# A change to a kernel

A Trainium2 kernel in raw Bass. Each change is traced through the code before it is run; then its result is given, and at the end why.

## The inputs

From the reference program:

~~~python
D_MODEL = 1024
BATCH = 1
SEQ = 1024
DEPTH = 2
DEC_BATCH = 8
DEC_SEQ = 1
PAST_LEN = 1024
PAGE_SIZE = 128
HEAD_DIM = 64
N_ATT_HEADS = 8
N_KV_HEADS = 2
GQA = N_ATT_HEADS // N_KV_HEADS
IDX_HEADS = 4
IDX_DIM = 64
TOPK_MAX = 256
CONV_WIDTH = 3
CONV_CH = 512
RWKV_HEADS = 8
RWKV_DIM = RWKV_HEADS * HEAD_DIM
LORA_W = 64
LORA_A = 64
LORA_G = 128
GN_EPS = 64e-5
CMP_BLOCK = 32
SEL_BLOCK = 64
CMP_PER_SEL = SEL_BLOCK // CMP_BLOCK
N_SEL_BLOCKS = 8
WINDOW = 512
N_BUCKETS = 32
MAX_DISTANCE = 128
N_EXPERTS = 16
N_GROUPS = 4
EXPERTS_PER_GROUP = N_EXPERTS // N_GROUPS
TOP_K = 2
D_EXPERT = 512
ROUTE_BLOCK = 128
Q_BLOCK = 128
N_EVEN = (DEPTH + 1) // 2
N_ODD = DEPTH // 2
RMS_EPS = 1e-6
NEG = -1e30
FORCE = 1e9
A_Q = N_ATT_HEADS * HEAD_DIM
A_KV = 2 * N_KV_HEADS * HEAD_DIM
MIX_WIDTH = A_Q + CONV_CH
EVEN_SPLITS = (A_Q, A_KV, IDX_HEADS * IDX_DIM, IDX_DIM, IDX_HEADS, CONV_CH, CONV_CH, CONV_CH)
C_SPLITS = (RWKV_DIM, RWKV_DIM, RWKV_DIM, LORA_W, LORA_A, LORA_G)
~~~

The reference program's inputs, by name, type and shape:

~~~text
x_prompt: float32 [1, 1024, 1024]
x_sample: float32 [8, 1, 1024]
c_prompt: float32 [1, 1024]
c_sample: float32 [8, 1024]
page_table: int32 [8, 8]
cache_a_kv: float32 [1, 80, 128, 2, 2, 64]
cache_a_kidx: float32 [1, 80, 128, 64]
state_b_conv: float32 [1, 8, 2, 512]
state_c_wkv: float32 [1, 8, 8, 64, 64]
state_c_shift: float32 [1, 8, 1792]
cache_d_cmp: float32 [1, 80, 128, 2, 2, 64]
cache_d_slc: float32 [1, 80, 128, 2, 2, 64]
cache_d_win: float32 [1, 8, 512, 2, 2, 64]
rel_bias: float32 [32, 8]
w_router: float32 [1024, 16]
b_router: float32 [16]
w_ada: float32 [2, 1024, 6144]
b_ada: float32 [2, 6144]
g_norm_mix: float32 [2, 1024]
g_norm_ffn: float32 [2, 1024]
w_expert_gate: float32 [2, 16, 1024, 512]
w_expert_up: float32 [2, 16, 1024, 512]
w_expert_down: float32 [2, 16, 512, 1024]
e_w_in: float32 [1, 1024, 2628]
e_w_out: float32 [1, 1024, 1024]
a_q_norm: float32 [1, 64]
a_k_norm: float32 [1, 64]
b_conv_w: float32 [1, 3, 512]
b_conv_b: float32 [1, 512]
o_w_in: float32 [1, 1024, 3096]
o_w_out: float32 [1, 1024, 1024]
c_mu: float32 [1, 1792]
c_w0: float32 [1, 512]
c_w_up: float32 [1, 64, 512]
c_a0: float32 [1, 512]
c_a_up: float32 [1, 64, 512]
c_g_up: float32 [1, 128, 512]
c_k_k: float32 [1, 512]
c_k_a: float32 [1, 512]
c_r_k: float32 [1, 8, 64]
c_ln_w: float32 [1, 512]
c_ln_b: float32 [1, 512]
d_q_norm: float32 [1, 64]
d_k_norm: float32 [1, 3, 64]
d_cmp_pe: float32 [1, 2, 32, 64]
d_cmp_w: float32 [1, 2, 2048, 64]
~~~

## The kernel

This version passes the check below. Parts that the changes do not touch are left out, as marked.

~~~python
import itertools
from contextlib import ExitStack
import numpy as np
import concourse.bass as bass
from concourse import mybir
F32 = mybir.dt.float32
U32 = mybir.dt.uint32
I32 = mybir.dt.int32
ALU = mybir.AluOpType
ACT = mybir.ActivationFunctionType
AX = mybir.AxisListType
P = 128
D = 1024
SEQ = 1024
DEPTH = 2
NB = 8
TILES = SEQ // P
TOK = SEQ + NB
KC = D // P
# ... lines 20 to 23 left out
PAST = 1024
# ... lines 25 to 29 left out
IDXH = 4
# ... lines 31 to 37 left out
NCMP = SEQ // CMP
# ... lines 39 to 66 left out
def signals(nc, ctx, names):
    return [ctx.enter_context(nc.semaphore(n)) for n in names.split()]
def tile_of(nc, ctx, name, shape, dt=F32):
    return ctx.enter_context(nc.sbuf_tensor(name, shape, dt, allow_name_mangling=True))
def bank_of(nc, ctx, name, shape):
    return ctx.enter_context(nc.psum_tensor(name, shape, F32, allow_name_mangling=True))
def clear_signals(nc, sems, pool_dma=()):
    for s in pool_dma:
        nc.gpsimd.dma_reset(range(s.num, s.num + 1))
    for s in sems:
        nc.gpsimd.sem_clear(s)
    nc.all_engine_barrier()
class InOrder:
    def __init__(self, eng):
        self.eng = eng
        self.count = {}
# ... lines 83 to 96 left out
def stage_constants(nc, G):
    with ExitStack() as c:
        lead = tile_of(nc, c, "lead_rows", [LEAD, P_ODD])
        zeroed, made, stored, started = signals(nc, c, "zeroed ident_made lead_stored x_loaded")
        with nc.Block() as block:
            @block.gpsimd
            def _(pool):
                pool.memset(G["ident"][:, :], 0.0).then_inc(zeroed, 1)
                pool.memset(G["ones"][:, :], 1.0).then_inc(zeroed, 1)
                pool.memset(lead[:, :], 0.0).then_inc(zeroed, 1)
                pool.wait_ge(zeroed, 3)
                pool.affine_select(out=G["ident"][:, :], in_=G["ident"][:, :], compare_op=ALU.not_equal,
                                   fill=1.0, base=0, pattern=[[-1, P]], channel_multiplier=1).then_inc(made, 1)
                pool.wait_ge(made, 1)
            @block.sync
            def _(sp):
# ... lines 113 to 118 left out
                sp.dma_start(G["z_even"][0:LEAD, :], lead[:, 0:P_EVEN])\
                  .then_inc(stored, 16)
                sp.dma_start(G["z_odd"][0:LEAD, :], lead[:, 0:P_ODD])\
                  .then_inc(stored, 16)
                sp.wait_ge(stored, 32)
                sp.wait_ge(started, 48)
        clear_signals(nc, [zeroed, made, stored, started])
ADA_RING = 4
ADA_Q = 32
ADA_COLS = 512
ADA_CHUNKS = DEPTH * 6 * D // ADA_COLS
ADA_GROUP = 4
NROW = 1 + NB
class BiasTables:
    CUTS = [(a, min(a + 512, OH_W)) for a in range(0, OH_W, 512)]
    ROW_CUTS = ((0, 512), (512, 1024), (1024, 1025))
    def __init__(self, nc, c):
# ... lines 136 to 144 left out
        self.near = tile_of(nc, c, "near_made", [P, NH, 2 * P])
# ... lines 146 to 149 left out
        self.sems = signals(nc, c, "tables_loaded table_made line_summed line_copied line_stored wins_loaded zeroed "
# ... lines 151 to 173 left out
    def store_banks(self, sp, G):
        sp.wait_ge(self.cols_copied, len(self.groups))
        sp.dma_start(G["near_d"], self.near[:, :, :]).then_inc(self.banks_stored, 16)
        sp.dma_start(G["cmp_bias_d"], self.cmp[:, :, :]).then_inc(self.banks_stored, 16)
        sp.wait_ge(self.row_copied, 3)
        sp.dma_start(G["row_bias_d"], self.rows[:, :]).then_inc(self.banks_stored, 16)
# ... lines 180 to 228 left out
        for h in range(NH):
            last = pe.matmul(self.win_ps[0][:, h * 64:(h + 1) * 64], self.cwin[:, h, :], self.turn[0:64, 64:P],
                             start=True, stop=True)
        last.then_inc(self.cols_summed, 1)
# ... lines 233 to 240 stand in the diff
        part = [tile_of(nc, c, f"mod_part{i}", [P, ADA_COLS]) for i in range(2)]
        B = BiasTables(nc, c)
        ct_ps = bank_of(nc, c, "cT_ps", [P, KC, NROW])
        part_ps = [bank_of(nc, c, f"mod_part_ps{i}", [P, ADA_COLS]) for i in range(2)]
        sum_ps = [bank_of(nc, c, f"mod_ps{i}", [NROW, ADA_COLS]) for i in range(2)]
        sems = signals(nc, c, "w0 w1 w2 w3 b_loaded0 b_loaded1 mod_stored0 mod_stored1 c_loaded silu_done cT_transposed "
                              "cT_cleared cT_ready fold_made parts_summed part_copied mod_summed mod_ready")
        w_loaded, b_loaded, mod_stored = sems[0:4], sems[4:6], sems[6:8]
        (c_loaded, silu_done, cT_transposed, cT_cleared, cT_ready, fold_made, parts_summed, part_copied, mod_summed,
         mod_ready) = sems[8:]
        def columns(q):
            layer, at = divmod(q * ADA_COLS, 6 * D)
            return layer, slice(at, at + ADA_COLS)
        def group_columns(j):
            layer, at = divmod(j * ADA_GROUP * ADA_COLS, 6 * D)
            return layer, slice(at, at + ADA_GROUP * ADA_COLS)
        with nc.Block() as block:
            @block.sync
            def _(sp):
# ... lines 260 to 266 stand in the diff
                            sp.wait_ge(mod_ready, (j - 1) * ADA_GROUP)
                        layer, cols = group_columns(j)
                        sp.dma_start(bias[j % 2][:, :], G["b_ada"][layer, cols].partition_broadcast(NROW))\
                          .then_inc(b_loaded[j % 2], 16)
                    if q >= ADA_RING:
                        sp.wait_ge(parts_summed, q - ADA_RING + 1)
                    layer, cols = columns(q)
                    sp.dma_start(w[q % ADA_RING][:, :, :], G["w_ada"][layer].rearrange("(k p) n -> p k n", p=P)[:, :, cols])\
                      .then_inc(w_loaded[q % ADA_RING], 16)
                    if q == ADA_RING - 1:
# ... lines 277 to 284 stand in the diff
                B.gpsimd(pool)
            @block.scalar
            def _(act):
                act.wait_ge(c_loaded, 32)
                act.activation(c_sb[:, :], c_sb[:, :], ACT.Silu).then_inc(silu_done, 1)
                def store(j):
# ... lines 291 to 306 stand in the diff
                pe.wait_ge(silu_done, 1)
                for k in range(KC):
                    last = pe.transpose(ct_ps[:, k, :], c_sb[:, k * P:(k + 1) * P], G["ident"][0:NROW, 0:NROW])
                last.then_inc(cT_transposed, 1)
                B.sum_lines(pe)
                pe.wait_ge(cT_ready, 1)
                pe.wait_ge(fold_made, 4)
                def fold_parts(q):
                    pe.wait_ge(part_copied, q + 1)
                    if q >= 2:
# ... lines 317 to 323 stand in the diff
                    for k in range(KC):
                        strip = slice(k % 4 * ADA_Q, (k % 4 + 1) * ADA_Q)
                        last = pe.matmul(part_ps[q % 2][strip, :], cT[:, k, :], w[q % ADA_RING][:, k, :],
                                         start=(k < 4), stop=(k >= 4))
                    last.then_inc(parts_summed, 1)
                    if q:
# ... lines 330 to 336 stand in the diff
                dve.wait_ge(cT_cleared, 1)
                dve.wait_ge(cT_transposed, 1)
                dve.tensor_copy(cT[:, :, 0:NROW], ct_ps[:, :, :]).then_inc(cT_ready, 1)
                dve.tensor_copy(fold[:, :], G["ident"][:, 0:NROW]).then_inc(fold_made, 1)
                for g in range(1, 4):
                    dve.wait_ge(fold_made, g)
                    dve.tensor_tensor(fold[:, :], fold[:, :], G["ident"][:, g * ADA_Q:g * ADA_Q + NROW], ALU.add)\
# ... lines 344 to 350 stand in the diff
                        if j >= 2:
                            dve.wait_ge(mod_stored[j % 2], 16 * (j // 2))
                    dve.wait_ge(mod_summed, q + 1)
                    dve.tensor_tensor(m_sb[j % 2][:, at], sum_ps[q % 2][:, :], bias[j % 2][:, at], ALU.add)\
                       .then_inc(mod_ready, 1)
# ... lines 356 to 361 stand in the diff
    NM = TILES + 1
    with ExitStack() as c:
        gain = tile_of(nc, c, "gain_b", [P, D])
        amp = tile_of(nc, c, "amp_b", [P, 2, D])
        shift = tile_of(nc, c, "shift_b", [P, 2, D])
        h = [tile_of(nc, c, f"h_tile{i}", [P, D]) for i in range(RING)]
        junk = [tile_of(nc, c, f"sq_rows{i}", [P, D]) for i in range(2)]
        ss = tile_of(nc, c, "h_ss", [P, 4, NM])
        hT_ps = [bank_of(nc, c, f"hT_ps{i}", [P, KC, P]) for i in range(RING)]
        names = "gain_loaded shift_loaded ss_filled amp_made squares_summed mean_made rms_made rstd_made h_scaled h_made " \
                "h_transposed copied h_stored0 h_stored1 h_stored2"
        sems = signals(nc, c, names)
        (gain_loaded, shift_loaded, ss_filled, amp_made, squares_summed, mean_made, rms_made, rstd_made, h_scaled, h_made,
         h_transposed, copied), h_stored = sems[0:12], sems[12:]
        def rows_of(t):
            return (P, 0) if t < TILES else (NB, 1)
        def trio(g):
            return slice(g * TRIO, (g + 1) * TRIO)
        with nc.Block() as block:
            @block.sync
            def _(sp):
                sp.dma_start(gain[:, :], gain_dram.partition_broadcast(P)).then_inc(gain_loaded, 16)
                for j, dst, sem in ((first + 1, amp, gain_loaded), (first, shift, shift_loaded)):
                    cols = slice(j * D, (j + 1) * D)
                    sp.dma_start(dst[:, 0, :], G["mod"][0, layer, cols].partition_broadcast(P)).then_inc(sem, 16)
                    sp.dma_start(dst[0:NB, 1, :], G["mod"][1:1 + NB, layer, cols]).then_inc(sem, 16)
# ... lines 388 to 392 left out
                if rows_dram is not None:
                    for t in range(NM):
                        rows, _ = rows_of(t)
                        sp.wait_ge(h_made, t + 1)
                        sp.dma_start(rows_dram[t * P:t * P + rows, :], h[t % RING][0:rows, :]).then_inc(h_stored[t % RING], 16)
                    for i in range(RING):
                        sp.wait_ge(h_stored[i], 16 * (NM // RING))
            @block.gpsimd
            def _(pool):
                pool.memset(ss[:, :, :], 1.0).then_inc(ss_filled, 1)
                if router is not None:
                    router.gpsimd(pool, G)
            @block.scalar
            def _(act):
# ... lines 407 to 417 left out
                def copy_tile(t):
                    rows, _ = rows_of(t)
                    act.wait_ge(h_transposed, t + 1)
                    act.copy(featT[:, :, t * P:t * P + rows], hT_ps[t % RING][:, :, 0:rows]).then_inc(copied, 1)
# ... lines 422 to 437 left out
            def _(dve):
# ... lines 439 to 445 left out
                def one(t):
                    rows, kind = rows_of(t)
                    hs = h[t % RING][0:rows, :]
                    if t >= RING:
                        dve.wait_ge(h_transposed, t - RING + 1)
                        if rows_dram is not None:
                            dve.wait_ge(h_stored[t % RING], 16 * (t // RING))
# ... lines 453 to 479 left out
            def _(pe):
                for t in range(NM):
                    rows, _ = rows_of(t)
                    if t >= RING:
                        pe.wait_ge(copied, t - RING + 1)
# ... lines 485 to 499 left out
        clear_signals(nc, sems + (router.sems if router is not None else []))
class SampleStrips:
    def __init__(self, nc, c):
        self.rows = tile_of(nc, c, "smp_T", [P, KC, ADA_Q])
        self.fold = tile_of(nc, c, "smp_fold", [P, NB])
        self.part = [tile_of(nc, c, f"smp_part{i}", [P, 512]) for i in range(2)]
        self.part_ps = [bank_of(nc, c, f"smp_part_ps{i}", [P, 512]) for i in range(2)]
        self.sum_ps = [bank_of(nc, c, f"smp_ps{i}", [NB, 512]) for i in range(2)]
        self.sems = signals(nc, c, "smp_cleared smp_ready smp_fold_made smp_parts_summed smp_part_copied smp_summed")
        (self.cleared, self.ready, self.fold_made, self.parts_summed, self.part_copied, self.summed) = self.sems
    def gpsimd(self, pool):
        pool.memset(self.rows[:, :, :], 0.0).then_inc(self.cleared, 1)
    def prepare(self, dve, G):
        dve.tensor_copy(self.fold[:, :], G["ident"][:, 0:NB]).then_inc(self.fold_made, 1)
# ... lines 514 to 519 left out
    def sum_parts(self, pe, i, w, n):
        if i == 0:
            pe.wait_ge(self.ready, 1)
        if i >= 2:
            pe.wait_ge(self.part_copied, i - 1)
# ... lines 525 to 528 left out
    def copy_parts(self, act, i, n):
        act.wait_ge(self.parts_summed, i + 1)
        if i >= 2:
            act.wait_ge(self.summed, i - 1)
        act.copy(self.part[i % 2][:, 0:n], self.part_ps[i % 2][:, 0:n]).then_inc(self.part_copied, 1)
    def fold_parts(self, pe, i, n, taken):
        if i == 0:
            pe.wait_ge(self.fold_made, 4)
        pe.wait_ge(self.part_copied, i + 1)
        if i >= 2:
            pe.wait_ge(taken, i - 1)
        pe.matmul(self.sum_ps[i % 2][:, 0:n], self.fold[:, :], self.part[i % 2][:, 0:n], start=True, stop=True)\
          .then_inc(self.summed, 1)
# ... lines 542 to 545 left out
class ProjectWeights:
    def __init__(self, nc, c, w_dram, width):
        self.view = w_dram.rearrange("(k p) n -> p k n", p=P)
        self.chunks = even_chunks(width)
        n = self.chunks[0][1]
        self.w = [tile_of(nc, c, f"w_cols{i}", [P, KC, n]) for i in range(2)]
        self.loaded = signals(nc, c, "w_loaded0 w_loaded1")
    def load(self, sp, i):
        c0, n = self.chunks[i]
        for part in range(2):
# ... lines 556 to 564 left out
def stage_project(nc, G, W, prompt_rows, sample_rows, fill=False):
# ... lines 566 to 604 left out
            def _(pool):
                S.gpsimd(pool)
# ... lines 607 to 662 left out
        sems = signals(nc, c, "w_loaded0 w_loaded1 gate_loaded mix_summed mix_gated x_added s_gated s_added")
# ... lines 664 to 678 left out
            def _(pool):
                S.gpsimd(pool)
# ... lines 681 to 695 left out
            def _(act):
                for half in range(2):
                    S.copy_parts(act, half, 512)
# ... lines 699 to 716 left out
    G["near"] = tile_of(nc, c, "near_bias", [P, NH, 2 * P])
    G["far_mask"] = tile_of(nc, c, "causal_bank", [P, 15 * P])
# ... lines 719 to 727 left out
        loaded, filled, masked = sems = signals(nc, c, "banks_loaded filled masked")
        with nc.Block() as block:
            @block.gpsimd
            def _(pool):
                make_far_mask(pool, G["far_mask"], filled, masked)
            @block.sync
            def _(sp):
                sp.dma_start(G["near"][:, :, :], G["near_d"]).then_inc(loaded, 16)
                if cmp_bias is not None:
                    sp.dma_start(cmp_bias[:, :, :], G["cmp_bias_d"]).then_inc(loaded, 16)
                sp.dma_start(G["row_bias"][:, :], G["row_bias_d"]).then_inc(loaded, 16)
                sp.wait_ge(loaded, 48 if cmp_bias is not None else 32)
# ... lines 740 to 742 left out
class AttendUnits:
    def __init__(self, nc, c):
# ... lines 745 to 753 left out
        self.sems = signals(nc, c, "lg_summed lg_masked mask_kept bias_made exp_done p_transposed pT_copied pv_summed "
                                   "o_scaled o_inverted")
        (self.lg_summed, self.lg_masked, self.mask_kept, self.bias_made, self.exp_done, self.p_transposed, self.pT_copied,
         self.pv_summed, self.o_scaled, self.o_inverted) = self.sems
    def bias(self, pool, step, n, mask, mask_near, near_head, at):
# ... lines 759 to 812 left out
class TopByBits:
    BITS = range(30, -1, -1)
    def __init__(self, nc, c, rows, width, name, rank=None):
        self.sign = tile_of(nc, c, f"{name}_signed", [rows, width])
        self.flag = tile_of(nc, c, f"{name}_flag", [rows, width])
        self.rank = rank if rank is not None else tile_of(nc, c, f"{name}_rank", [rows, width])
        self.count = tile_of(nc, c, f"{name}_count", [rows, 1])
        self.need = tile_of(nc, c, f"{name}_need", [rows, 1])
        self.side = tile_of(nc, c, f"{name}_side", [rows, 1])
        self.drop = tile_of(nc, c, f"{name}_drop", [rows, 1], U32)
        self.guess = [tile_of(nc, c, f"{name}_guess{i}", [rows, 1], U32) for i in range(2)]
# ... lines 824 to 832 left out
        now, then = self.guess[b % 2], self.guess[1 - b % 2]
# ... lines 834 to 838 left out
    def finish(self, dve, step, sem, x, n):
# ... lines 840 to 847 left out
def stage_even_prompt(nc, G):
    ident, featT, near, far_mask, z = G["ident"], G["featT"], G["near"], G["far_mask"], G["z_even"]
    kv_out = G["a_kv_p"][0, 0].rearrange("s two kv d -> s (two kv d)")
    with ExitStack() as c:
# ... lines 852 to 866 left out
        rel = [tile_of(nc, c, f"rel{i}", [P, SEQ]) for i in range(2)]
# ... lines 868 to 875 left out
        loaded, cleared, scaled = setup = signals(nc, c, "weights_loaded buffers_cleared gain_scaled")
        with nc.Block() as block:
            @block.sync
            def _(sp):
                for j in range(3):
                    sp.dma_start(cw[:, j, :], G["b_conv_w"][0, j].partition_broadcast(P)).then_inc(loaded, 16)
                sp.dma_start(cw[:, 3, :], G["b_conv_b"][0].partition_broadcast(P)).then_inc(loaded, 16)
                for kv in range(NKV):
                    sp.dma_start(gq[kv * HD:(kv + 1) * HD, :], G["a_q_norm"][0].unsqueeze(1)).then_inc(loaded, 16)
                sp.dma_start(gk[:, :], G["a_k_norm"][0].partition_broadcast(P)).then_inc(loaded, 16)
            @block.gpsimd
            def _(pool):
                for buf in (qTz[0][:, :, :], qTz[1][:, :, :], att.biased[0][:, :], att.biased[1][:, :], score[0][:, 0:P],
                            score[1][:, 0:P], score[2][:, 0:P]):
                    pool.memset(buf, 0.0).then_inc(cleared, 1)
            @block.vector
            def _(dve):
                dve.wait_ge(loaded, 112)
                dve.tensor_scalar(gq[:, :], gq[:, :], HD ** -0.5, None, ALU.mult).then_inc(scaled, 1)
# ... lines 895 to 1190 left out
class SampleState:
    def __init__(self, nc, c):
        self.Qz = tile_of(nc, c, "Qz", [P, NB, NH])
        self.KnT = tile_of(nc, c, "KnT", [P, 2, NB])
        self.Vn = tile_of(nc, c, "Vn", [1, 2, NB, P])
        self.mask = tile_of(nc, c, "s_mask", [NB * NH, PAST + 1])
        self.scale = tile_of(nc, c, "s_scale", [NB * NH, 3])
        self.o = tile_of(nc, c, "s_o", [P, 2, P])
        self.cat = tile_of(nc, c, "s_cat", [NB, D])
def strip_of(b):
    return slice(b % 4 * 32, b % 4 * 32 + NH), b // 4
def sample_logits(nc, G, st, load_keys, keys, load_more, more, n_tiles, branch, KV, kidx=None):
# ... lines 1203 to 1207 left out
    steps = 4 if kidx else 2
# ... lines 1209 to 1220 left out
        sems = signals(nc, c, "more_loaded0 more_loaded1 staged k_transposed kT_copied "
                              "ki_transposed kiT_copied l_summed l_copied r_summed r_copied l_stored")
# ... lines 1223 to 1229 left out
            def _(sp):
                for b in range(NB):
                    load_keys(sp, b, KV, keys_loaded[b])
                sp.wait_ge(l_stored, stores * NB)
            @block.gpsimd
            def _(pool):
                for b in range(NB):
                    if more and b >= TURN:
                        pool.wait_ge(ki_transposed if kidx else k_transposed, b - 1)
                    load_more(pool, b, KV, Ki[b % TURN] if kidx else None, more_loaded[b % TURN])
# ... lines 1240 to 1319 left out
def sample_attend(nc, G, st, n_tiles, branch, KV, first_key, gate, accumulate):
# ... lines 1321 to 1324 left out
    with ExitStack() as c:
# ... lines 1326 to 1332 left out
        sems = signals(nc, c, "l_loaded masked max_made exp_done scaled transposed pT_copied o_summed")
# ... lines 1334 to 1336 left out
            def _(sp):
                sp.dma_start(S[:, :], G["s_logits"][:, 0:W]).then_inc(l_loaded, 16)
# ... lines 1339 to 1360 left out
            def _(act):
                act.wait_ge(max_made, 1)
                act.activation(S[:, :], S[:, :], ACT.Exp, bias=mx[:, 0:1], accum_out=mx[:, 1:2]).then_inc(exp_done, 1)
# ... lines 1364 to 1380 left out
        clear_signals(nc, sems)
def sample_concat(nc, G, st, layer_kind="even"):
    ident, featT = G["ident"], G["featT"]
    with ExitStack() as c:
        t_ps = bank_of(nc, c, "s_cat_ps", [P, KC, NB])
        sems = signals(nc, c, "o_stored cat_loaded cat_transposed")
# ... lines 1387 to 1391 left out
            def _(pe):
                pe.wait_ge(cat_loaded, 48 if odd else 32)
                for k in range(KC):
                    last = pe.transpose(t_ps[:, k, :], st.cat[:, k * P:(k + 1) * P], ident[0:NB, 0:NB])
                last.then_inc(cat_transposed, 1)
            @block.vector
            def _(dve):
                dve.wait_ge(cat_transposed, 1)
                dve.tensor_copy(featT[:, :, SEQ:TOK], t_ps[:, :, :])
# ... lines 1401 to 1413 left out
        clear_signals(nc, sems)
# ... lines 1415 to 1419 left out
def stage_even_sample(nc, G):
# ... lines 1421 to 1426 left out
    with ExitStack() as c:
# ... lines 1428 to 1432 left out
        with ExitStack() as c2:
# ... lines 1434 to 1444 left out
            sems = signals(nc, c2, "z_loaded w_loaded cleared expand_cut1 expand_made normed mean_made rms_made kn_ready "
                                   "transposed conv_step u_made conv_made stored")
            (z_loaded, w_loaded, cleared, expand_cut1, expand_made, normed, mean_made, rms_made, kn_ready, transposed,
             conv_step, u_made, conv_made, stored) = sems
            with nc.Block() as block:
                @block.sync
                def _(sp):
# ... lines 1452 to 1461 left out
                    sp.dma_start(kv_out[:, KVW:A_KV], zs[:, E_V:E_QI]).then_inc(stored, 16)
                    sp.dma_start(G["a_kidx_s"][0, :, 0, :], zs[:, E_KI:E_WI]).then_inc(stored, 16)
                    sp.dma_start(G["b_conv_s"][0, :, 0, :], buf[:, 1, :]).then_inc(stored, 16)
                    sp.wait_ge(kn_ready, 1)
                    sp.dma_start(kv_out[:, 0:KVW], qn[:, 4, :, :].rearrange("p a d -> p (a d)")).then_inc(stored, 16)
                    sp.wait_ge(u_made, 1)
                    sp.dma_start(G["b_conv_s"][0, :, 1, :], tmp[:, 0, :]).then_inc(stored, 16)
                    sp.wait_ge(stored, 80)
# ... lines 1470 to 1492 left out
                def _(act):
                    act.wait_ge(mean_made, 1)
                    act.activation(rms[:, 1, :], rms[:, 0, :], ACT.Sqrt).then_inc(rms_made, 1)
                @block.tensor
                def _(pe):
                    pe.wait_ge(kn_ready, 1)
                    for g in range(5):
                        pe.transpose(t_ps[:, g, :], qn[:, g, :, :].rearrange("p a d -> p (a d)"), ident[0:NB, 0:NB])
                    for g in range(5):
                        last = pe.transpose(i_ps[:, g, :], zs[:, E_QI + g * HD:E_QI + (g + 1) * HD], ident[0:NB, 0:NB])
                    last.then_inc(transposed, 1)
                @block.vector
                def _(dve):
# ... lines 1506 to 1517 left out
                    for kv in range(NKV):
                        cols = slice(kv * GQA * HD, (kv + 1) * GQA * HD)
# ... lines 1520 to 1531 left out
                    for kv in range(NKV):
                        half = slice(kv * HD, (kv + 1) * HD)
# ... lines 1534 to 1536 left out
                    dve.tensor_copy(QiT[:, :, :], i_ps[:, 0:IDXH, :].rearrange("p i b -> p b i"))
                    dve.tensor_copy(KiN[:, :], i_ps[:, IDXH, :])
            clear_signals(nc, sems)
        KV = tile_of(nc, c, "s_KV", [P, NB * PAGES, A_KV])
        def load_keys(sp, b, KV, sem):
            page_loads(sp, G, b, range(PAGES), kv_cache, lambda j: KV[:, b * PAGES + j, :], sem)
        def load_index(pool, b, KV, Ki, sem):
# ... lines 1544 to 1560 stand in the diff
                    dve.wait_ge(rel_loaded, 16)
                    step(dve.tensor_scalar(score[:, :], rel[:, 0, :], wi[:, 0:1], None, ALU.mult), scored)
                    for i in range(1, IDXH):
                        step(dve.scalar_tensor_tensor(score[:, :], rel[:, i, :], wi[:, i:i + 1], score[:, :],
                                                      ALU.mult, ALU.add), scored)
                    top.begin(dve, step, picked, score[:, :], PAST + 1)
                    for b in top.BITS:
                        top.round(dve, step, picked, b, PAST + 1)
                    top.finish(dve, step, picked, score[:, :], PAST + 1)
                    step(dve.tensor_scalar(score[:, :], top.flag[:, :], -NEG, NEG, ALU.mult, ALU.add), mask_made)
                    dve.wait_ge(spread, 1)
                    for i, (a, e) in enumerate(spans):
# ... lines 1573 to 1583 stand in the diff
ALWAYS = -(-2 * TOK // P)
NT = TILES + 1
EPG = NEXP // NGRP
RINGS = 3
PLAN_RING, PLAN_NEED, PLAN_RUN, PLAN_LAST, PLAN_STORED = range(5)
PLAN_ROWS = 5
class Routing:
    def __init__(self, nc, c):
        self.idx = tile_of(nc, c, "moe_idx", [P, NT, 2], I32)
        self.plan = tile_of(nc, c, "moe_plan", [1, PLAN_ROWS, BLOCKS], I32)
        self.wts = tile_of(nc, c, "moe_wts", [P, NT, 2])
        self.s = tile_of(nc, c, "moe_s", [P, NT, NEXP])
def stack_identities(pool, step, G, sem, fold, n):
    step(pool.tensor_copy(fold, G["ident"][:, 0:n]), sem)
    for g in range(1, 4):
        step(pool.tensor_tensor(fold, fold, G["ident"][:, g * 32:g * 32 + n], ALU.add), sem)
class Router:
    def __init__(self, nc, c, M):
        self.s = M.s
        self.w = tile_of(nc, c, "w_router_sb", [P, KC, 32])
        self.part = tile_of(nc, c, "r_part_sum", [P, P])
        self.fold = tile_of(nc, c, "r_fold", [P, NEXP])
        self.part_ps = bank_of(nc, c, "r_part_ps", [P, 512])
        self.l_ps = bank_of(nc, c, "r_l_ps", [P, NT, NEXP])
        self.sems = signals(nc, c, "router_loaded router_cleared r_fold_made r_parts_summed r_part_copied r_summed s_made")
        (self.loaded, self.cleared, self.fold_made, self.parts_summed, self.part_copied, self.summed, self.made) = self.sems
# ... lines 1610 to 1616 left out
    def sum_parts(self, pe, featT, t, rows):
        if t == 0:
            pe.wait_ge(self.loaded, 16)
        if t:
            pe.wait_ge(self.part_copied, t)
# ... lines 1622 to 1625 left out
    def copy_parts(self, act, t, rows):
        act.wait_ge(self.parts_summed, t + 1)
        if t:
            act.wait_ge(self.summed, t)
        act.copy(self.part[:, 0:rows], self.part_ps[:, 0:rows]).then_inc(self.part_copied, 1)
    def fold_parts(self, pe, t, rows):
        if t == 0:
            pe.wait_ge(self.fold_made, 4)
        pe.wait_ge(self.part_copied, t + 1)
        pe.matmul(self.l_ps[0:rows, t, :], self.part[:, 0:rows], self.fold[:, :], start=True, stop=True)\
          .then_inc(self.summed, 1)
    def scores(self, act):
        act.wait_ge(self.cleared, 2)
        act.wait_ge(self.summed, NT)
        act.activation(self.s[:, 0:TILES, :], self.l_ps[:, 0:TILES, :], ACT.Sigmoid).then_inc(self.made, 1)
        act.activation(self.s[0:NB, TILES, :], self.l_ps[0:NB, TILES, :], ACT.Sigmoid).then_inc(self.made, 1)
class ExpertWeights:
    def __init__(self, nc, c, G, layer):
# ... lines 1644 to 1653 left out
        self.sems = signals(nc, c, "wg_loaded wu_loaded wd_loaded x_gathered")
        self.loaded, self.gathered = self.sems[0:3], self.sems[3]
# ... lines 1656 to 1663 left out
def stage_route(nc, G, M, X):
    ones = G["ones"]
    PAIRS, GROUP = 2 * NT, 3
    with ExitStack() as c:
# ... lines 1668 to 1676 left out
        fold = tile_of(nc, c, "r_fold", [P, 32])
# ... lines 1678 to 1695 left out
        part = tile_of(nc, c, "r_part", [P, 2, NT])
# ... lines 1697 to 1708 left out
        sems = signals(nc, c, names)
        (b_loaded, filled, cut, chain, took_made, pos_summed, rows_hit, parts_hit, slots_summed, slots_made,
         folded, strips_summed, strip_copied) = sems
        with nc.Block() as block:
            @block.sync
            def _(sp):
                sp.dma_start(br[:, :], G["b_router"].partition_broadcast(P)).then_inc(b_loaded, 16)
                for e in range(RINGS):
                    for m in range(3):
                        X.load(sp, m, e)
# ... lines 1719 to 1736 left out
            def _(pe):
# ... lines 1738 to 1755 left out
                pe.matmul(slot_ps[:, :], strip[:, :], fold[:, :], start=True, stop=True).then_inc(slots_summed, 1)
# ... lines 1757 to 1853 left out
def stage_experts(nc, G, M, X):
# ... lines 1855 to 1857 left out
    with ExitStack() as c:
# ... lines 1859 to 1868 left out
        sems = signals(nc, c, "sid_ready x_transposed xT_dve xT_act g_summed u_summed silu_done hid_made hid_transposed "
                              "hT_copied y_summed y_dve y_act y_stored pool_passed act_passed")
# ... lines 1871 to 1886 left out
        with nc.Block() as block:
            @block.sync
            def _(sp):
                summed = (g_summed, u_summed, y_summed)
# ... lines 1891 to 1997 left out
def stage_combine(nc, G, layer, M, gate_row, last):
    x = G["x"]
    RING = 4
    with ExitStack() as c:
        gate = tile_of(nc, c, "m_gate", [P, 2, D])
        y = [[tile_of(nc, c, f"m_y{s}{j}", [P, D]) for j in range(2)] for s in range(RING)]
        sems = signals(nc, c, "gate_loaded y_weighted y_summed y_gated x_added y_got0 y_got1 y_got2 y_got3 x_stored")
        (loaded, weighted, summed, gated, x_added), gathered, x_stored = sems[0:5], sems[5:9], sems[9]
        def rows_of(t):
            return (P, 0) if t < TILES else (NB, 1)
# ... lines 2008 to 2030 left out
            def _(act):
                for t in range(NT):
                    rows, _ = rows_of(t)
                    first = y[t % RING][0][0:rows, :]
                    act.wait_ge(gathered[t % RING], 32 * (t // RING + 1))
                    act.activation(first, first, ACT.Copy, scale=M.wts[0:rows, t, 0:1]).then_inc(weighted, 1)
# ... lines 2037 to 2051 left out
def moe_sublayer(nc, G, layer):
    with ExitStack() as c:
        M = Routing(nc, c)
# ... lines 2055 to 2064 left out
class RwkvWeights:
    def __init__(self, nc, c):
        self.mu = tile_of(nc, c, "c_mu_b", [P, P_C])
        self.w0 = tile_of(nc, c, "c_w0_b", [P, RW])
        self.a0 = tile_of(nc, c, "c_a0_b", [P, RW])
        self.kk = tile_of(nc, c, "c_kk_b", [P, RW])
        self.ka = tile_of(nc, c, "c_ka_b", [P, RW])
        self.up = tile_of(nc, c, "c_up", [P, RW])
        self.g_up = tile_of(nc, c, "c_gup", [P, RW])
# ... lines 2074 to 2080 left out
class RwkvInputs:
    def __init__(self, nc, c, bank_a, bank_b, bank_c, bank_t):
# ... lines 2083 to 2090 left out
        self.sems = signals(nc, c, "rw_z_loaded rw_mixed rw_low_made rw_low_T rw_lowT_copied rw_up_summed rw_sig_w "
                                   "rw_sig_a rw_a_shifted rw_w_shifted rw_sq_made rw_norm_made rw_chain rw_g_copied")
# ... lines 2093 to 2100 left out
            def _(sp):
                if load is not None:
                    load(sp, z, prev, z_loaded)
            @block.gpsimd
            def _(pool):
                pool.wait_ge(mixed, 1)
                pool.tensor_copy(q[R, RQ_R, :], z[R, O_R:O_K])
                pool.tensor_copy(q[R, RQ_V, :], z[R, O_V:O_WD])
# ... lines 2109 to 2162 left out
def stage_rwkv_prompt(nc, G):
    ident, featT, z_dram = G["ident"], G["featT"], G["z_odd"]
    NC = P // CH
    NPAIR = NH // 2
# ... lines 2167 to 2169 left out
    with ExitStack() as c:
# ... lines 2171 to 2183 left out
        after = tile_of(nc, c, "m_after", [P, P])
# ... lines 2185 to 2206 left out
        A = [tile_of(nc, c, f"rw_A{i}", [P, 2, NPAIR, P]) for i in range(2)]
        AT = [tile_of(nc, c, f"rw_AT{i}", [P, 2, NPAIR, P]) for i in range(2)]
        spare = featT[:, 4:8, :].rearrange("p k n -> p (k n)")[:, 0:4 * 2 * NPAIR * P]\
# ... lines 2210 to 2222 left out
        loaded, filled, cut, made = setup = signals(nc, c, "rw_loaded rw_filled rw_cut rw_masks")
        with nc.Block() as block:
            @block.sync
            def _(sp):
                W.load(sp, G, loaded)
                sp.dma_start(rk[:, :], G["c_r_k"][0].rearrange("h d -> (h d)").partition_broadcast(P)).then_inc(loaded, 16)
                sp.dma_start(lnw[:, :], G["c_ln_w"][0].partition_broadcast(P)).then_inc(loaded, 16)
                sp.dma_start(lnb[:, :], G["c_ln_b"][0].partition_broadcast(P)).then_inc(loaded, 16)
                sp.wait_ge(loaded, 16 * 11)
# ... lines 2232 to 2252 left out
            def _(dve):
                dve.wait_ge(cut, 11)
                dve.tensor_scalar(nup[:, :], excl[:, :], -1.0, None, ALU.mult)
                dve.tensor_scalar(nlow[:, :], after[:, :], -1.0, None, ALU.mult)
# ... lines 2257 to 2728 left out
def stage_rwkv_sample(nc, G):
    z = G["z_odd"]
    R = NB * NH
    with ExitStack() as c:
        W = RwkvWeights(nc, c)
        banks = [bank_of(nc, c, f"rs_ps{i}", [P, 512]) for i in range(4)]
        I = RwkvInputs(nc, c, banks[0], banks[1], banks[2], banks[3][:, :].rearrange("p (h s) -> p h s", h=4))
        (loaded,) = setup = signals(nc, c, "rs_loaded")
        with nc.Block() as block:
            @block.sync
            def _(sp):
                W.load(sp, G, loaded)
                sp.wait_ge(loaded, 16 * 8)
# ... lines 2742 to 2753 left out
        sems = signals(nc, c, "q_stored q_spread s_loaded decay_made chain sq_made rms_made state_made row_made stored")
        q_stored, q_spread, s_loaded, decay_made, chain, sq_made, rms_made, state_made, row_made, stored = sems
# ... lines 2756 to 2776 left out
            def _(act):
                act.wait_ge(q_spread, 16 * NB)
                act.activation(v7[:, RQ_SW, :], v7[:, RQ_SW, :], ACT.Exp, scale=-DECAY).then_inc(decay_made, 1)
                act.wait_ge(sq_made, 1)
                act.activation(st[:, 2:3], st[:, 1:2], ACT.Sqrt).then_inc(rms_made, 1)
# ... lines 2782 to 2818 left out
class Compressed:
    def __init__(self, nc, c):
        self.KT = tile_of(nc, c, "cmp_KT", [P, 1 + NB, NCMP])
        self.V = tile_of(nc, c, "cmp_V", [NCMP, 1 + NB, P])
        self.V4 = tile_of(nc, c, "cmp_V4", [P, P])
# ... lines 2824 to 2845 left out
        sems = signals(nc, c, "cmp_loaded cmp_rows0 cmp_rows1 cmp_pe_T cmp_pe_ready cmp_filled cmp_bank0 "
                              "cmp_bank1 cmp_bank2 cmp_bank3 cmp_copied_dve cmp_copied_act cmp_summed cmp_pos_ready "
                              "cmp_kc_made cmp_vT_made cmp_sq_made cmp_ss_summed cmp_ms_made cmp_rms_made cmp_rstd_made "
                              "cmp_v_T cmp_v_copied cmp_w_cleared cmp_w_loaded")
        more_loaded = signals(nc, c, "cmp_more0 cmp_more1")
        loaded, rows_loaded, (peT, pe_ready, filled) = sems[0], sems[1:3], sems[3:6]
# ... lines 2852 to 2982 left out
def stage_nsa_prompt(nc, G, C):
    ident, featT, near, far_mask, z = G["ident"], G["featT"], G["near"], G["far_mask"], G["z_odd"]
# ... lines 2985 to 2993 left out
    with ExitStack() as c:
# ... lines 2995 to 3022 left out
        loaded, cleared, cut, forced, scaled = setup = signals(nc, c, "w_loaded cleared cut forced scaled")
        with nc.Block() as block:
            @block.sync
            def _(sp):
                for kv in range(NKV):
                    sp.dma_start(gq[kv * HD:(kv + 1) * HD, :], G["d_q_norm"][0].unsqueeze(1)).then_inc(loaded, 16)
                for i in range(2):
                    sp.dma_start(gk[:, i, :], G["d_k_norm"][0, 1 + i].partition_broadcast(P)).then_inc(loaded, 16)
            @block.gpsimd
            def _(pool):
# ... lines 3033 to 3048 left out
                for kv in range(NKV):
                    for g in range(GQA):
                        part = slice(g * NCMP, (g + 1) * NCMP)
# ... lines 3052 to 3077 left out
        def cols(t):
            return slice(t * P, (t + 1) * P)
# ... lines 3080 to 3347 left out
def stage_nsa_sample(nc, G, C):
# ... lines 3349 to 3357 left out
    with ExitStack() as c:
        st = SampleState(nc, c)
        QzAll = st.Qz
        with ExitStack() as c2:
# ... lines 3362 to 3390 left out
            with nc.Block() as block:
                @block.sync
                def _(sp):
# ... lines 3394 to 3422 left out
                    sp.wait_ge(stored, 96)
# ... lines 3424 to 3435 left out
                def _(act):
                    act.copy(cbias_rows[:, :], row_bias[:, CMP - 1:PAST:CMP]).then_inc(bias_copied, 1)
# ... lines 3438 to 3554 left out
        (cleared,) = sems = signals(nc, c, "mask_cleared")
        with nc.Block() as block:
            @block.vector
            def _(dve):
                step = InOrder(dve)
                step(dve.memset(st.mask[:, PAST - WINDOW:PAST + 1], 0.0), cleared)
                step(dve.memset(st.mask[:, PAST - WINDOW:PAST - WINDOW + 1], NEG), cleared)
        clear_signals(nc, sems)
# ... lines 3563 to 3565 left out
        sample_attend(nc, G, st, NW, 1, KV, PAST - WINDOW, 2, True)
        sample_concat(nc, G, st, "odd")
def build_program(nc, dram):
    G = dict(dram)
    def scratch(name, shape, dt=F32):
        G[name] = nc.dram_tensor(name, shape, dt).ap()
    scratch("mod", [1 + NB, DEPTH, 6 * D])
    scratch("z_even", [LEAD + TOK, P_EVEN])
    scratch("z_odd", [LEAD + TOK, P_ODD])
    scratch("s_logits", [NB * NH, PAST + 1])
    scratch("s_rel", [NB, IDXH, PAST + 1])
# ... lines 3577 to 3584 left out
    scratch("row_bias_d", [NB * NH, PAST + 1])
# ... lines 3586 to 3588 left out
    with ExitStack() as c:
        G["ident"] = tile_of(nc, c, "ident", [P, P])
        G["ones"] = tile_of(nc, c, "ones", [P, P])
        G["pages"] = tile_of(nc, c, "pages", [1, NB * PAGES], I32)
# ... lines 3593 to 3598 stand in the diff
                W = ProjectWeights(nc, c3, G["e_w_in"][0], P_EVEN)
                stage_modulate(nc, G, 0, G["g_norm_mix"][0], 0, following=W)
                stage_project(nc, G, W, G["z_even"][LEAD:Z_S], G["z_even"][Z_S:Z_S + NB], True)
            with ExitStack() as c3:
# ... lines 3603 to 3608 left out
        with ExitStack() as c2:
            G["featT"] = tile_of(nc, c2, "featT", [P, KC, TOK])
# ... lines 3611 to 3652 left out
~~~

## The check

Each version is built for the chip and then run in the instruction-level simulator with its race detector on. The run must end, and the outputs must be finite and agree with the reference within bounds. A version can fail by a data race, a semaphore race, a deadlock, NaN or inf, wrong values, a read of memory that it has not written, or a refusal by the build. The simulator fills memory that was never written with NaN and refuses most reads of bytes that still belong to an earlier tile.

## Change 1, to the kernel above

~~~diff
--- before.py
+++ after.py
@@ -233,8 +233,7 @@
 def stage_ada(nc, G):
     with ExitStack() as c:
         c_sb = tile_of(nc, c, "c_rows", [NROW, D])
-        cT = tile_of(nc, c, "cT", [P, KC, ADA_Q])
-        fold = tile_of(nc, c, "fold", [P, NROW])
+        cT, fold = G["ada_cT"], G["ada_fold"]
         w = [tile_of(nc, c, f"w_ada{i}", [P, KC, ADA_COLS]) for i in range(ADA_RING)]
         bias = [tile_of(nc, c, f"b_ada_rows{i}", [NROW, ADA_GROUP * ADA_COLS]) for i in range(2)]
         m_sb = [tile_of(nc, c, f"mod_rows{i}", [NROW, ADA_GROUP * ADA_COLS]) for i in range(2)]
@@ -260,7 +259,7 @@
                 sp.dma_start(c_sb[0:1, :], G["c_prompt"]).then_inc(c_loaded, 16)
                 sp.dma_start(c_sb[1:NROW, :], G["c_sample"]).then_inc(c_loaded, 16)
                 B.load_tables(sp, G)
-                for q in range(ADA_CHUNKS):
+                for q in range(ADA_CHUNKS // DEPTH):
                     j = q // ADA_GROUP
                     if q % ADA_GROUP == 0:
                         if j >= 2:
@@ -277,8 +276,7 @@
                         B.store_line(sp, G)
                     if q == ADA_RING:
                         B.load_windows(sp, G)
-                    if q == 3 * ADA_RING:
-                        B.store_banks(sp, G)
+                B.store_banks(sp, G)
             @block.gpsimd
             def _(pool):
                 pool.memset(cT[:, :, :], 0.0).then_inc(cT_cleared, 1)
@@ -291,16 +289,16 @@
                     act.wait_ge(mod_ready, (j + 1) * ADA_GROUP)
                     layer, cols = group_columns(j)
                     act.dma_start(G["mod"][:, layer, cols], m_sb[j % 2][:, :]).then_inc(mod_stored[j % 2], 16)
-                for q in range(ADA_CHUNKS):
+                for q in range(ADA_CHUNKS // DEPTH):
                     if q >= 2:
                         act.wait_ge(mod_summed, q - 1)
                     act.wait_ge(parts_summed, q + 1)
                     act.copy(part[q % 2][:, :], part_ps[q % 2][:, :]).then_inc(part_copied, 1)
                     if q % ADA_GROUP == 2 and q > ADA_GROUP:
                         store(q // ADA_GROUP - 1)
-                store(ADA_CHUNKS // ADA_GROUP - 1)
-                act.wait_ge(mod_stored[0], 16 * (ADA_CHUNKS // ADA_GROUP // 2))
-                act.wait_ge(mod_stored[1], 16 * (ADA_CHUNKS // ADA_GROUP // 2))
+                store(ADA_CHUNKS // DEPTH // ADA_GROUP - 1)
+                act.wait_ge(mod_stored[0], 16 * (ADA_CHUNKS // DEPTH // ADA_GROUP // 2))
+                act.wait_ge(mod_stored[1], 16 * (ADA_CHUNKS // DEPTH // ADA_GROUP // 2))
                 act.wait_ge(B.banks_stored, 48)
             @block.tensor
             def _(pe):
@@ -317,7 +315,7 @@
                         pe.wait_ge(mod_ready, q - 1)
                     pe.matmul(sum_ps[q % 2][:, :], fold[:, :], part[q % 2][:, :], start=True, stop=True)\
                       .then_inc(mod_summed, 1)
-                for q in range(ADA_CHUNKS):
+                for q in range(ADA_CHUNKS // DEPTH):
                     pe.wait_ge(w_loaded[q % ADA_RING], 16 * (q // ADA_RING + 1))
                     if q >= 2:
                         pe.wait_ge(part_copied, q - 1)
@@ -330,7 +328,7 @@
                         fold_parts(q - 1)
                     if q == 2 * ADA_RING:
                         B.turn_columns(pe)
-                fold_parts(ADA_CHUNKS - 1)
+                fold_parts(ADA_CHUNKS // DEPTH - 1)
             @block.vector
             def _(dve):
                 B.make_table(dve)
@@ -344,7 +342,7 @@
                        .then_inc(fold_made, 1)
                 B.copy_lines(dve)
                 B.copy_rows(dve)
-                for q in range(ADA_CHUNKS):
+                for q in range(ADA_CHUNKS // DEPTH):
                     j, at = q // ADA_GROUP, slice(q % ADA_GROUP * ADA_COLS, (q % ADA_GROUP + 1) * ADA_COLS)
                     if q % ADA_GROUP == 0:
                         dve.wait_ge(b_loaded[j % 2], 16 * (j // 2 + 1))
@@ -356,6 +354,82 @@
                     if q == 2 * ADA_RING - 1:
                         B.copy_columns(dve)
         clear_signals(nc, sems + B.sems)
+class AdaBehind:
+    N = ADA_CHUNKS // DEPTH
+    HALF = KC // 2
+    RING = 3
+    def __init__(self, nc, c, G, spare, spare_free, spare_count):
+        def rows_of(tile):
+            return tile.rearrange("p (k n) -> p k n", k=self.HALF)
+        size = self.HALF * ADA_COLS
+        self.w = [rows_of(G["near"].rearrange("p h x -> p (h x)")), rows_of(spare[:, 0:size]),
+                  rows_of(spare[:, size:2 * size])]
+        self.spare_free, self.spare_count = spare_free, spare_count
+        bank = G["far_mask"]
+        self.part = [bank[:, 0:ADA_COLS], bank[:, ADA_COLS:2 * ADA_COLS]]
+        self.m = bank[0:NROW, 2 * ADA_COLS:3 * ADA_COLS]
+        self.bias = tile_of(nc, c, "late_bias", [1, ADA_COLS])
+        self.part_ps = [bank_of(nc, c, f"late_part_ps{i}", [P, ADA_COLS]) for i in range(2)]
+        self.sum_ps = [bank_of(nc, c, f"late_ps{i}", [NROW, ADA_COLS]) for i in range(2)]
+        self.loaded = signals(nc, c, "late_loaded0 late_loaded1 late_loaded2")
+        self.steps = signals(nc, c, "late_bias_loaded late_stored late_half_summed late_part_copied late_summed late_made")
+        self.b_loaded, self.stored, self.half_summed, self.part_copied, self.summed, self.made = self.steps
+        self.sems = self.loaded + self.steps
+    def cols(self, q):
+        return slice(q * ADA_COLS, (q + 1) * ADA_COLS)
+    def sync(self, sp, G):
+        w = G["w_ada"][DEPTH - 1].rearrange("(k p) n -> p k n", p=P)
+        for q in range(self.N):
+            for h in range(2):
+                n = 2 * q + h
+                if n == 1:
+                    sp.wait_ge(self.spare_free, self.spare_count)
+                if n >= self.RING:
+                    sp.wait_ge(self.half_summed, n - self.RING + 1)
+                sp.dma_start(self.w[n % self.RING], w[:, h * self.HALF:(h + 1) * self.HALF, self.cols(q)])\
+                  .then_inc(self.loaded[n % self.RING], 16)
+            if q:
+                sp.wait_ge(self.summed, q)
+            sp.dma_start(self.bias[:, :], G["b_ada"][DEPTH - 1:DEPTH, self.cols(q)]).then_inc(self.b_loaded, 16)
+        sp.wait_ge(self.stored, 16 * self.N)
+    def tensor(self, pe, G):
+        def fold_parts(q):
+            pe.wait_ge(self.part_copied, q + 1)
+            if q >= 2:
+                pe.wait_ge(self.made, q - 1)
+            pe.wait_ge(self.b_loaded, 16 * (q + 1))
+            pe.matmul(self.sum_ps[q % 2][:, :], G["ada_fold"][:, :], self.part[q % 2], start=True, stop=False)
+            pe.matmul(self.sum_ps[q % 2][:, :], G["ones"][0:1, 0:NROW], self.bias[:, :], start=False, stop=True)\
+              .then_inc(self.summed, 1)
+        for q in range(self.N):
+            if q >= 2:
+                pe.wait_ge(self.part_copied, q - 1)
+            for h in range(2):
+                n = 2 * q + h
+                pe.wait_ge(self.loaded[n % self.RING], 16 * (n // self.RING + 1))
+                for k in range(self.HALF):
+                    last = pe.matmul(self.part_ps[q % 2][k * ADA_Q:(k + 1) * ADA_Q, :], G["ada_cT"][:, h * self.HALF + k, :],
+                                     self.w[n % self.RING][:, k, :], start=(h == 0), stop=(h == 1))
+                last.then_inc(self.half_summed, 1)
+                if q and h == 0:
+                    fold_parts(q - 1)
+        fold_parts(self.N - 1)
+    def scalar(self, act, G):
+        def finish(q):
+            if q:
+                act.wait_ge(self.stored, 16 * q)
+            act.wait_ge(self.summed, q + 1)
+            act.copy(self.m, self.sum_ps[q % 2][:, :]).then_inc(self.made, 1)
+            act.wait_ge(self.made, q + 1)
+            act.dma_start(G["mod"][:, DEPTH - 1, self.cols(q)], self.m).then_inc(self.stored, 16)
+        for q in range(self.N):
+            act.wait_ge(self.half_summed, 2 * q + 2)
+            if q >= 2:
+                act.wait_ge(self.summed, q - 1)
+            act.copy(self.part[q % 2], self.part_ps[q % 2][:, :]).then_inc(self.part_copied, 1)
+            if q:
+                finish(q - 1)
+        finish(self.N - 1)
 def stage_modulate(nc, G, layer, gain_dram, first, rows_dram=None, following=None, router=None):
     x, featT = G["x"], G["featT"]
     RING, TRIO = 3, 3
@@ -1544,17 +1618,23 @@
             page_loads(pool, G, b, range(PAGES), ki_cache, lambda j: Ki[:, j, :], sem)
         sample_logits(nc, G, st, load_keys, PAGES, load_index, PAGES, PAGES, 0, KV, (QiT, KiN))
         with ExitStack() as c2:
-            rel = tile_of(nc, c2, "s_rel_rows", [NB, IDXH, PAST + 1])
+            rel_room = tile_of(nc, c2, "s_rel_rows", [P, IDXH * (PAST + 1)])
+            rel = rel_room[0:NB, :].rearrange("p (i n) -> p i n", i=IDXH)
             score = tile_of(nc, c2, "s_score", [NB, PAST + 1])
             top = TopByBits(nc, c2, NB, PAST + 1, "s_top")
             m_ps = bank_of(nc, c2, "s_m_ps", [R, 3, 512])
             sems = signals(nc, c2, "rel_loaded scored picked mask_made spread")
             rel_loaded, scored, picked, mask_made, spread = sems
+            A = AdaBehind(nc, c2, G, rel_room, scored, IDXH)
             spans = ((0, 512), (512, 1024), (1024, 1025))
             with nc.Block() as block:
                 @block.sync
                 def _(sp):
                     sp.dma_start(rel[:, :, :], G["s_rel"]).then_inc(rel_loaded, 16)
+                    A.sync(sp, G)
+                @block.scalar
+                def _(act):
+                    A.scalar(act, G)
                 @block.vector
                 def _(dve):
                     step = InOrder(dve)
@@ -1573,11 +1653,12 @@
                         dve.tensor_copy(st.mask[:, a:e], m_ps[:, i, 0:e - a])
                 @block.tensor
                 def _(pe):
+                    A.tensor(pe, G)
                     pe.wait_ge(mask_made, 1)
                     for i, (a, e) in enumerate(spans):
                         last = pe.matmul(m_ps[:, i, 0:e - a], expand[:, :], score[:, a:e], start=True, stop=True)
                     last.then_inc(spread, 1)
-            clear_signals(nc, sems)
+            clear_signals(nc, sems + A.sems)
         sample_attend(nc, G, st, PAGES, 0, KV, 0, 0, False)
         sample_concat(nc, G, st)
 BLOCKS = (2 * TOK + NEXP * (P - 1)) // P
@@ -3593,6 +3674,8 @@
         G["x"] = tile_of(nc, c, "x", [P, TILES + 1, D])
         with ExitStack() as c2:
             stage_constants(nc, G)
+            G["ada_cT"] = tile_of(nc, c2, "ada_cT", [P, KC, ADA_Q])
+            G["ada_fold"] = tile_of(nc, c2, "ada_fold", [P, NROW])
             stage_ada(nc, G)
             G["featT"] = tile_of(nc, c2, "featT", [P, KC, TOK])
             with ExitStack() as c3:
~~~

### Trace

1. The hunks in order.
- `stage_ada`: `cT` and `fold` become `G["ada_cT"]` and `G["ada_fold"]`.
- sync: the loop shrinks to `ADA_CHUNKS // DEPTH`, and `B.store_banks` moves behind it.
- scalar: the loop, the last `store` and the two `mod_stored` waits take the shorter count.
- tensor and vector: the loops and the last fold take the shorter count.
- New class `AdaBehind`: three weight slots (the near bank and two parts of `rel_room`), `part` and `m` in `far_mask`, a `late_bias` tile, four PSUM banks, nine semaphores.
- `stage_even_sample`: `rel` becomes a view of `rel_room`; A runs on sync, scalar and tensor; the clear list grows.
- `build_program`: allocates the two shared tiles before `stage_ada`.

2. Shortened counts. `ADA_CHUNKS` = 2*6*1024/512 = 24, so the loops run q = 0..11. `ADA_GROUP` is 4, so the groups are j = 0, 1, 2. `group_columns(2)` gives layer 0, columns 4096..6143, so layer 0 is fully covered.

3. Do the shorter loops in sync, tensor and vector balance? Bias for j=2 waits `mod_ready` at (2-1)*4 = 4, after group 0's additions. At q=4 the load waits `parts_summed` 1; at q=11 it waits 8. `w_loaded[3]` at q=11 needs 16*3 = 48, from q=3, 7, 11. The last fold is 11 and needs `part_copied` 12, which scalar supplies at q=11. `store_banks` used to run at q = 12, which no longer exists, so the move after the loop keeps its three 16-steps for `banks_stored` 48. `copy_columns` is reached at q=7 and `turn_columns` at q=8. These close.

4. Scalar's stores. In the loop, `if q % ADA_GROUP == 2 and q > ADA_GROUP` holds at q=6 (`store(0)`) and q=10 (`store(1)`). After the loop comes `store(12 // 4 - 1)` = `store(2)`. The increment is `.then_inc(mod_stored[j % 2], 16)`. So `mod_stored[0]` receives 16 from j=0 and 16 from j=2, total 32; `mod_stored[1]` receives 16.

5. Do the final waits cover them? Both read `16 * (ADA_CHUNKS // DEPTH // ADA_GROUP // 2)`: 24//2 = 12, 12//4 = 3, 3//2 = 1, so 16. For `mod_stored[1]` that is the whole total. For `mod_stored[0]` it is half. In the old code there were 6 groups, three per slot, and 16*3 = 48 matched exactly. The odd group count loses its remainder.

6. Is 16 on `mod_stored[0]` already met by `store(0)`? At j=2 vector runs `dve.wait_ge(mod_stored[j % 2], 16 * (j // 2))`, that is 16, before writing `m_sb[0]`. `store(2)` waits `mod_ready` 12, which lies behind that. So the value is at least 16 before `store(2)` is even issued, and scalar's closing wait passes at once.

7. Does any other wait close `store(2)`? `act.wait_ge(B.banks_stored, 48)` counts three other DMAs, issued from sync. The Trainium skill's page on DMA says completion is not FIFO and that only the full count on a transfer's own semaphore says the data has landed. No later vector trip waits 32, since j stops at 2. Nothing orders the completion of `store(2)`.

8. What follows it? `clear_signals(nc, sems + B.sems)` runs `nc.gpsimd.sem_clear(s)` for `mod_stored0`, then a barrier of engines. The 16 increments of `store(2)` may arrive before or after that clear, and no wait separates them. The barrier orders engines, not this DMA of scalar's in flight. Beyond that, `m_sb[0]` is released while the DMA may still read it, and layer 0 columns 4096..6143 of `mod` are read later with no wait on that store. The clear comes first in the program.

9. Remaining places: shapes in `AdaBehind`. Near is [128, 8, 256] = 2048 columns = 4*512. `rel_room` has 4*1025 = 4100 columns; the two slots end at 4096. `far_mask` is 1920 wide and use ends at 1536. PSUM: 3 for `m_ps`, 2 and 2, total 7 of 8 banks. The K=1 bias matmul takes `ones[0:1, 0:9]` and `bias` [1, 512], both starting at partition 0. Legal.

10. Does a weight load overwrite `rel` too early? The n=0 half goes to the near bank; n=1 waits `scored` 4. The four score steps (one `tensor_scalar`, three `scalar_tensor_tensor`) give exactly 4, after the last read of `rel`. It holds.

11. Ring counts. n=3 waits `half_summed` 1, n=12 waits 10, n=23 waits 21; each proves that half n-3 was consumed. `late_loaded` at n=23 wants 16*8 = 128, met by n = 2, 5, ..., 23. Bias for q waits `summed` q, given by `fold_parts(q-1)`, which runs after h=0 of q, whose load was issued beforehand. No cycle.

12. Part and sum banks. PE reuses `part_ps` at q=2 after `part_copied` 1; scalar reuses `part` after `summed` 1; `sum_ps` at q=2 waits `made` 1. `m` waits `stored` 16*q before each copy, and the DMA waits `made` q+1. The final sync wait is 16*12 = 192, all twelve stores. Each PSUM strip lies in its own quadrant with `start` at h=0 only, and the PSUM page makes zero regions per quadrant. Fine.

13. Is the shared state filled? `cT` is zeroed by Pool, its first nine columns are copied by vector, and `fold` is finished before `fold_made` 4; both tiles now outlive `stage_ada`. Whether near and `far_mask` are needed again after this block rests on left-out lines and is not decided here.

14. Weighing. The late path shows no fault in the printed lines. The shortened `mod_stored[0]` wait stops at 16 of 32 on every schedule, so the clear of that semaphore is unordered with `store(2)`'s increments. The associated memory accesses could be reported as a data race, but they come after the clear in program order. The forecast is a semaphore race at the end of `stage_ada`.

Verdict before the run: it fails with a semaphore race (chance of passing: 4 in 100).

### Result

The version failed with a semaphore race.

~~~text
SemaphoreRace: Pool (I-545) clears semaphore 123:mod_stored0 from 32 to 0 but is not ordered after these increments of it, which may then land after it:
  Activation (I-232) (incremented it to 32)
~~~

## Trying a fix

Step 5 found it. Activation's I-232 is `store(2)`, which takes `mod_stored0` to 32. Pool's I-545 clears that semaphore from 32 to 0 after a wait for only 16. The closing wait has to count both even groups; slot 1 already matches.

~~~diff
--- before.py
+++ after.py
@@ -298,5 +298,5 @@
                         store(q // ADA_GROUP - 1)
                 store(ADA_CHUNKS // DEPTH // ADA_GROUP - 1)
-                act.wait_ge(mod_stored[0], 16 * (ADA_CHUNKS // DEPTH // ADA_GROUP // 2))
+                act.wait_ge(mod_stored[0], 16 * ((ADA_CHUNKS // DEPTH // ADA_GROUP + 1) // 2))
                 act.wait_ge(mod_stored[1], 16 * (ADA_CHUNKS // DEPTH // ADA_GROUP // 2))
                 act.wait_ge(B.banks_stored, 48)
~~~

The wait now asks for 16 * ((3 + 1) // 2) = 32, exactly what `store(0)` and `store(2)` give, so it can be met and the clear follows both. `mod_stored1` keeps 16 for `store(1)`. The main risk is a fault that this one hid: `AdaBehind` overwrites `near` and `far_mask`, whose later use rests on left-out lines. The printed counts of the late path all close, so a pass is likely. Chance of passing: 86 in 100.

The patched version passed the check.

The pass confirms that the longer wait can be met and orders the clear behind `store(2)`; it also shows no further fault in the late path in the simulator. The patched version was not run on a chip. The patch cures the fault: the wait covers the transfer itself. It gives up only the unsafe overlap of `store(2)` with the clear, and every part of the change stays.

## Why change 1 failed

The rule that decides the case is the one that the message applies: a clear of a semaphore must be ordered after the increments made before it, or they may land after it; the Trainium skill's page on DMA says that only the full count shows that a transfer's data has landed. Before the change an even number of groups, three per slot, made the halved count exact at 48 for each semaphore. A chip is exposed too: an increment landing after the clear would leave a stale count, and `m_sb[0]` could be given to a later tile while the transfer still reads it. How often that would happen was not measured.

The trace in hindsight. The forecast was right. Step 5 decided it, and steps 6 to 8 removed the other waits that might have covered `store(2)`. The message settles that the clear of `mod_stored0` is the unordered event, and it shows that the increments had reached 32 in that run, one of the two orders that step 8 left open. The pass of the patched version settles, for the simulator, the late path of steps 9 to 12 and the doubt in step 13 about `near` and `far_mask`, which rested on left-out lines. Step 8's later read of `mod` also rests partly on left-out lines.

To carry over. When a change shortens a loop whose stores alternate between two semaphores, recount the increments of each one: a closing wait that divides the group count by two and drops the remainder is short for the first slot once that count is odd, and the clear behind it loses its order.
